# A change to a kernel

A Trainium2 kernel in raw Bass. Each change is traced through the code before it is run; then its result is given, and at the end why.

## The inputs

From the reference program:

~~~python
D_MODEL = 1024
BATCH = 1
SEQ = 256
DEPTH = 1
HEAD_DIM = 64
N_HEADS = D_MODEL // HEAD_DIM
N_HEADS_MOBA = N_HEADS // 2
N_HEADS_DIL = N_HEADS - N_HEADS_MOBA
MOBA_BLOCK = 256
MOBA_TOPK = 3
Q_BLOCK = 128
DILATED_BRANCHES = ((128, 1), (512, 4), (2048, 16))
D_FF = ((8 * D_MODEL // 3 + 255) // 256) * 256
ROPE_THETA = 10000.0
RMS_EPS = 1e-6
NEG_INF = -1e30
ATTN_SCALE = 1.0 / math.sqrt(HEAD_DIM)
kernel_name = "hybrid_moba_dilated_parallel_heads"
_drawn_inputs = setup_inputs
def setup_inputs(seed: int = 0) -> dict:
    key = jax.random.key(seed)
    ks = jax.random.split(key, 12)
    f32 = jnp.float32
    x = jax.random.normal(ks[0], (BATCH, SEQ, D_MODEL), f32)
    attn_norm = 1.0 + 0.02 * jax.random.normal(ks[1], (D_MODEL,), f32)
    w_in = jax.random.normal(ks[2], (D_MODEL, 3 * D_MODEL), f32) * D_MODEL ** -0.5
    moba_out_norm = 1.0 + 0.02 * jax.random.normal(ks[3], (N_HEADS_MOBA * HEAD_DIM,), f32)
    dil_out_norm = 1.0 + 0.02 * jax.random.normal(ks[4], (N_HEADS_DIL * HEAD_DIM,), f32)
    w_out = jax.random.normal(ks[5], (D_MODEL, D_MODEL), f32) * D_MODEL ** -0.5
    ffn_norm = 1.0 + 0.02 * jax.random.normal(ks[6], (D_MODEL,), f32)
    w_gate = jax.random.normal(ks[7], (D_MODEL, D_FF), f32) * D_MODEL ** -0.5
    w_up = jax.random.normal(ks[8], (D_MODEL, D_FF), f32) * D_MODEL ** -0.5
    w_down = jax.random.normal(ks[9], (D_FF, D_MODEL), f32) * D_FF ** -0.5
    final_norm = 1.0 + 0.02 * jax.random.normal(ks[10], (D_MODEL,), f32)
    return {"x": x, "attn_norm": attn_norm, "w_in": w_in,
            "moba_out_norm": moba_out_norm, "dil_out_norm": dil_out_norm,
            "w_out": w_out, "ffn_norm": ffn_norm, "w_gate": w_gate,
            "w_up": w_up, "w_down": w_down, "final_norm": final_norm}
def setup_inputs(seed=0):
    import zlib
    import numpy as np
    out = dict(_drawn_inputs(seed))
    spreads = {}
    factors = {'moba_out_norm': 5.565, 'dil_out_norm': 5.325, 'ffn_norm': 4.907, 'final_norm': 2.935}
    for name, (base, spread) in spreads.items():
        noise = np.random.default_rng([zlib.crc32(name.encode()), seed]).standard_normal(out[name].shape)
        drawn = base * np.exp(spread * noise) if base else spread * noise
        out[name] = __import__('jax').numpy.asarray(drawn.astype(out[name].dtype))
    for name, factor in factors.items():
        out[name] = (out[name] * factor).astype(out[name].dtype)
    return out
~~~

## The kernel

This version passes the check below. Parts that the changes do not touch are left out, as marked.

~~~python
import concourse.bass as bass
from concourse import mybir
from contextlib import ExitStack
SEQ, D_MODEL, HEAD_DIM, D_FF = 256, 1024, 64, 2816
EPS = 1e-6
MEAN_SCALE = D_MODEL ** -0.5
P = 128
SH = SEQ // P
KT = D_MODEL // P
NB = 512
GW = D_MODEL // 2
GH = GW // HEAD_DIM
HPAIRS = GH // 2
WARM = 8
SINGLES = KT
RING = 12
QUAD = 4
NQ = RING // QUAD
FC = 256
NCH = D_FF // FC
FT = FC // P
QKV_BLOCKS = 6 * KT
# ... lines 23 to 28 left out
FIRST_QUADS = 2
OUT_BLOCKS = KT * D_MODEL // NB
GU_BLOCKS = KT
DOWN_BLOCKS = FT * D_MODEL // NB
STEP_BLOCKS = GU_BLOCKS + DOWN_BLOCKS
FFN0 = QKV_BLOCKS + OUT_BLOCKS
STEP1 = FFN0 + GU_BLOCKS
# ... lines 36 to 53 stand in the diff
MASK_W = P + SEQ
C_END = C_MASK + 2 * MASK_W
G_ATTN, G_MIX, G_FFN, G_END = 0, KT, 2 * KT, 3 * KT
FRONT_W = 480
# ... lines 58 to 152 left out
def build(nc, x, first, weights, gains, final_norm, table, out):
# ... lines 154 to 156 left out
    with ctx:
        def sb(name, shape, dt=f32):
# ... lines 159 to 165 stand in the diff
        x_hi = sb("x_hi", [P, KT, SEQ], f32r)
# ... lines 167 to 174 stand in the diff
        rope_b = sb("rope_b", [P, GW])
# ... lines 176 to 190 stand in the diff
        rsum_squares = sb("rsum_squares", [P, 2 * SH, SQ])
        rsums = sb("rsums", [P, 2, SH, GH])
        gain = sb("gain", [P, G_END])
        warm_out = sb("warm_out", [P, 2])
# ... lines 195 to 198 left out
        rstd = sb("rstd", [P, 10])
# ... lines 200 to 203 left out
        turned_sums = nc.dram_tensor("turned_sums", (2 * SH, SQ, P), f32, kind="Internal")
        o_squares, o_halves = rot[:, 1, 0, :], rot[:, 1, 1, 0:SEQ]
# ... lines 206 to 212 stand in the diff
            first_dst.append(room[:, word:word + width])
            for k in row_blocks:
                first_x[k] = room[:, word:word + SEQ]
                word += SEQ
            for b in blocks:
# ... lines 218 to 227 stand in the diff
        in_x = [sem(f"in_x{s}") for s in range(SH)]
        x0_hi = sem("x0_hi")
# ... lines 230 to 237 left out
        hi_ready = sem("hi_ready")
        lo_ready = sem("lo_ready")
        hi_single = sem("hi_single")
        lo_single = sem("lo_single")
        blk_done = sem("blk_done")
        xt_pe = sem("xt_pe")
        xt_hi = sem("xt_hi")
        xt_lo = sem("xt_lo")
# ... lines 246 to 251 left out
        in_p = [sem(f"in_p{i}") for i in range(LANDINGS)]
# ... lines 253 to 256 left out
        scored = sem("scored")
        max_ready = sem("max_ready")
        exp_done = sem("exp_done")
        valued = sem("valued")
# ... lines 261 to 265 left out
        o_squared = sem("o_squared")
# ... lines 267 to 270 left out
        ot_lo = sem("ot_lo")
        sq_done = sem("sq_done")
        consts_ready = sem("consts_ready")
# ... lines 274 to 287 stand in the diff
        fin_ready = sem("fin_ready")
        fin_dve = sem("fin_dve")
# ... lines 290 to 296 left out
        def _(sp):
            def pair(q, pos, h):
                first = 2 * h
                sp.dma_start(raw[:, pos * QUAD + first:pos * QUAD + first + 2, :].rearrange("p b n -> p (b n)"),
                             weights[bass.ds(q - FIRST_QUADS, 1), :, first * NB:(first + 2) * NB]
                             .rearrange("q p n -> (q p) n")).then_inc(raw_full[2 * pos + h], 16)
# ... lines 303 to 315 left out
            for pos in range(1, NQ):
                for h in range(2):
                    sp.wait_ge(lo_ready, 2 * pos + h + 1)
                    pair(NQ + pos, pos, h)
            sp.dma_start(tab[:, C_MASK:C_END], table[:, C_MASK:C_END]).then_inc(in_mask, 16)
            def ring_quad(r, pos):
                for h in range(2):
# ... lines 323 to 335 stand in the diff
                             rsum_squares[:, n, :]).then_inc(out_sums[n], 16)
            def sums_back(n):
                sp.wait_ge(out_sums[n], 16)
                if n < SH:
                    sp.wait_ge(turned, 6)
                else:
                    sp.wait_ge(o_ready, n - 1)
# ... lines 343 to 345 left out
            def item(it):
                kind, n = it
                if kind == "place":
# ... lines 349 to 351 left out
                    for i in range(JS):
                        sp.dma_start(*place(n, i)).then_inc(in_p[n % LANDINGS], 16)
# ... lines 354 to 357 left out
            for r in range(2, HR):
                for pos in range(NQ):
# ... lines 360 to 379 stand in the diff
            sp.wait_ge(fin_dve, 2)
            sp.dma_start(out[0, P:2 * P, NB:2 * NB], normed[:, 1, 1, :]).then_inc(out_sent, 16)
# ... lines 382 to 389 stand in the diff
            def x_turn(j):
                dst = bank[4 + j]
                for a in range(2):
                    for s in range(SH):
                        kt = 2 * j + a
                        ins = pe.transpose(dst[:, a * SEQ + s * P:a * SEQ + (s + 1) * P],
                                           xs[:, s, kt * P:(kt + 1) * P], ident)
                ins.then_inc(xt_pe, 1)
            def item(it):
                kind = it[0]
                if kind == "turn":
                    _, g, qk_i, s = it
# ... lines 402 to 529 left out
            for i in range(QKV_BLOCKS, FFN0, QUAD):
                for h in range(SH * QUAD):
                    out_block(i + h % QUAD, h // QUAD)
# ... lines 533 to 601 stand in the diff
                        pe.wait_ge(lo_ready, FFN0 // 2 + k // 2 + 1)
# ... lines 603 to 609 stand in the diff
                    first_chunk(k, s)
                if k == 1:
                    item(("ffnturn", 2))
                    item(("ffnturn", 3))
# ... lines 614 to 624 stand in the diff
            act.wait_ge(warm_ready, 1)
            act.activation(warm_out[:, 0:1], warm[:, 0:1], ACT.Exp)
            def ring_loads(p):
                return 16 * (p // (RING // 2) + (0 if p % (RING // 2) < SINGLES // 2 else 1))
            def split_hi(slot, pos, loads, done):
                act.wait_ge(raw_full[pos], loads)
                if done is not None:
                    act.wait_ge(blk_done, done)
                act.activation(w_hi[:, slot:slot + 2, :], raw[:, slot:slot + 2, :], ACT.Copy).then_inc(hi_ready, 1)
# ... lines 634 to 636 left out
            def split_pair(p):
                split_hi(2 * p % RING, p % (RING // 2), ring_loads(p), 2 * p - 10 if p >= RING // 2 else None)
# ... lines 639 to 674 left out
            def item(it):
# ... lines 676 to 725 left out
                elif kind == "place":
# ... lines 727 to 730 left out
                    for i in range(JS):
                        act.dma_start(*place(T, i)).then_inc(in_p[T % LANDINGS], 16)
# ... lines 733 to 736 left out
            for i in range(FFN0):
                for it in ACT_PLAN.get(i, []):
# ... lines 739 to 786 stand in the diff
                sum_squares(xs[:, s, cols], cols.stop - cols.start, dst[:, 8 + s:9 + s], MEAN_SCALE)
            def finish(n):
                act.wait_ge(rstd_ready, rstd_count["final"])
                act.wait_ge(gained, n + 1)
                act.activation(normed[:, 0, n, :], normed[:, 0, n, :], ACT.Copy,
                               scale=rstd[:, 8:9]).then_inc(fin_ready, 1)
# ... lines 793 to 804 left out
        def _(dve):
            dve.memset(warm[:], 0.0).then_inc(warm_ready, 1)
            dve.memset(rsums[:], 1.0).then_inc(inverted, 1)
            def split_lo(slot, ready):
                dve.wait_ge(hi_ready, ready)
                dve.tensor_tensor(w_lo[:, slot:slot + 2, :], raw[:, slot:slot + 2, :],
                                  w_hi[:, slot:slot + 2, :].bitcast(f32), ALU.subtract).then_inc(lo_ready, 1)
            def split_pair(p):
                split_lo(2 * p % RING, p + 1)
# ... lines 814 to 859 left out
            def item(it):
# ... lines 861 to 934 left out
                elif kind == "residual":
                    g, n = it[1] // 2, it[1] % 2
                    dve.wait_ge(blk_done, QKV_BLOCKS + 8 * g + 4 * n + 4)
                    for s in range(SH):
# ... lines 939 to 941 left out
                        cols = xs[:, s, n * NB:(n + 1) * NB]
                        dve.scalar_tensor_tensor(cols, bank[2 * n + s][:], rstd[:, 2 + 2 * g + s:3 + 2 * g + s], cols,
                                                 ALU.mult, ALU.add).then_inc(res_done, 1)
                elif kind == "ffnturn":
                    ffn_turn(it[1])
            for i in range(FFN0):
                for it in DVE_PLAN.get(i, []):
# ... lines 949 to 1005 stand in the diff
                dve.tensor_tensor(xs[:, s, at], src[:, cols], xs[:, s, at], ALU.add).then_inc(res_done, 1)
            def with_gain(s, n, cols, done):
                at = slice(n * NB + cols.start, n * NB + cols.stop)
                dve.wait_ge(res_done, done)
# ... lines 1010 to 1028 stand in the diff
            dve.tensor_tensor_reduce(out=normed[:, 1, 1, right], in0=last, in1=last, scale=1.0 / D_MODEL,
                                     scalar=ms[:, 0:1], op0=ALU.mult, op1=ALU.add,
                                     accum_out=ms[:, 1:2]).then_inc(ms_end, 1)
            dve.wait_ge(rstd_ready, rstd_count["final"] + 1)
            dve.scalar_tensor_tensor(normed[:, 1, 1, right], last, rstd[:, 9:10], gain_out[:, NB + NH:2 * NB],
                                     ALU.mult, ALU.mult).then_inc(fin_dve, 1)
# ... lines 1035 to 1038 left out
        def _(pool):
# ... lines 1040 to 1060 left out
            def add_squares(n):
# ... lines 1062 to 1065 left out
                pool.tensor_tensor(o_sums[:, n % 2, :], o_halves[:, 0:P], o_halves[:, P:SEQ],
                                   ALU.add).then_inc(o_added, 1)
            def inverse_rms_of_o(g):
                c = slice(2 + 2 * g, 4 + 2 * g)
                pool.wait_ge(o_msq, g + 1)
                pool.tensor_tensor(rstd[:, c], msq[:, c], neg_half[:, c], ALU.pow).then_inc(rstd_ready, 1)
            for g in range(2):
                add_squares(2 * g)
# ... lines 1074 to 1079 stand in the diff
def kernel(**inputs):
    import numpy as np
# ... lines 1082 to 1107 left out
    get = {n: np.ascontiguousarray(a) for n, a in inputs.items()}
    def quads(w):
        return [np.concatenate(list(w[i:i + QUAD]), axis=1) for i in range(0, len(w), QUAD)]
# ... lines 1111 to 1120 left out
    def gate_up(c):
        cols = np.arange(c * FC, (c + 1) * FC)
        if c < NCH - 1:
# ... lines 1124 to 1131 stand in the diff
    loads += down(NCH - 1)
    x = get["x"]
    x_turned = x[0].T.reshape(KT, P, SEQ)
    first = np.concatenate([np.concatenate([x_turned[k] for k in row_blocks] + [qkv[b] for b in blocks], axis=1).reshape(-1)
# ... lines 1136 to 1147 left out
~~~

## The check

Each version is built for the chip and then run in the instruction-level simulator with its race detector on. The run must end, and the outputs must be finite and agree with the reference within bounds. A version can fail by a data race, a semaphore race, a deadlock, NaN or inf, wrong values, a read of memory that it has not written, or a refusal by the build. The simulator fills memory that was never written with NaN and refuses most reads of bytes that still belong to an earlier tile. The race detector takes semaphore waits and drains, with what follows from them, as order. Queue order serves between TensorE's matmuls and transposes, except in the row-tile case below; on another engine it does not order a compute instruction's write after an earlier compute instruction's read, whatever the distance. It also counts as data races, when nothing orders them, two engines on one PSUM bank and 32-partition quadrant, reads included; two matmuls from different row tiles of one tiling mode into one bank and quadrant; and two Pool instructions in which different Q7 cores both read or both write the same 16 partitions, the cores being counted from each operand's start partition. A wait on an engine's compute instruction covers its earlier compute instructions. Most reads of SBUF or PSUM bytes last written under another tensor's name are refused, padding included.

## Change 1, to the kernel above

~~~diff
--- before.py
+++ after.py
@@ -36,18 +36,28 @@
 LAG_HI, LAG_LO = 2, 4
 BLOCKS = FFN0 + NCH * STEP_BLOCKS
 PAIRS = BLOCKS // 2
-HR = (STEP1 + STEP_BLOCKS) // RING
-HI0, LO0 = (STEP1 + RING - LAG_HI) // 2, (STEP1 + RING - LAG_LO) // 2
+G_PAIRS = GU_BLOCKS // 2
+STEP1_PAIR = STEP1 // 2
+HR = STEP1 // RING
 EARLY_HI = (RING + QUAD) // 2
 TURN_BANK = (4, 5), (4, 6)
 VALUE_BANK = 7, 6
 SCORE_BANKS = (4, 5), (4, 5), (6, 7)
 NH = NB // 2
 SC_TILES = 6
+RAW_B12, RAW_B11, RAW_B21, RAW_B22, RAW_P, RAW_Q, RAW_R, RAW_S = range(8)
+H_A11, H_A22, H_A12, H_G, H_E, H_F, H_H = range(7)
+X_A21, X_A11, X_A22, X_A12 = range(4)
+FORMS_A, FORMS_B = range(RAW_B11, RAW_P + 1), range(RAW_Q, RAW_S + 1)
+PRODUCTS = {1: (H_A11, RAW_B11), 2: (H_A12, RAW_B21), 3: (H_H, RAW_B22), 4: (H_A22, RAW_S),
+            5: (H_E, RAW_P), 6: (H_F, RAW_R), 7: (H_G, RAW_Q)}
+PRODUCT_BANK = {1: 0, 2: 1, 5: 2, 3: 3, 7: 6, 6: 7, 4: 5}
+GU_BANK = 4
 COLUMNS = (0, 0), (0, 1), (1, 0), (1, 1), (0, 2), (1, 2)
 QKV_AT = {gw: n for n, gw in enumerate(COLUMNS)}
 SQUARES, LANDINGS = 3, 6
 ROOM = (LANDINGS + SQUARES) * NB + 2 * D_MODEL
+DRAW = ROOM - 8 * NB
 SQ = 32
 JS = P // SQ
 C_ID, C_KEYS, C_ROPE, C_MASK = 0, P, 2 * P, 2 * P + 2 * SH * HEAD_DIM
@@ -159,7 +169,7 @@
             return ctx.enter_context(nc.sbuf_tensor(name, shape, dt))
         def sem(name):
             return ctx.enter_context(nc.semaphore(name))
-        sb("front", [P, FRONT_W])
+        front = sb("front", [P, FRONT_W])
         raw = sb("raw", [P, RING, NB])
         w_hi = sb("w_hi", [P, RING, NB], f32r)
         w_lo = sb("w_lo", [P, RING, NB], f32r)
@@ -167,8 +177,8 @@
         x_lo = sb("x_lo", [P, KT, SEQ], f32r)
         o_hi = sb("o_hi", [P, KT, SEQ], f32r)
         o_lo = sb("o_lo", [P, KT, SEQ], f32r)
-        h_hi = sb("h_hi", [P, FT * SH, P], f32r)
-        h_lo = sb("h_lo", [P, FT * SH, P], f32r)
+        h_hi = sb("h_hi", [P, 2, 8, P], f32r)
+        h_lo = sb("h_lo", [P, 2, 8, P], f32r)
         xs = sb("xs", [P, SH, D_MODEL])
         rot = sb("rot", [P, 2, SH, GW])
         rope_a = sb("rope_a", [P, GW])
@@ -176,15 +186,15 @@
         vals = sb("vals", [P, 2, SH, GW])
         qkT_hi = sb("qkT_hi", [P, 2, HPAIRS, SEQ], f32r)
         qkT_lo = sb("qkT_lo", [P, 2, HPAIRS, SEQ], f32r)
-        qkT_first = sb("qkT_first", [P, 2, HPAIRS, P])
+        qkT_first = vals[:, 1, :, :].rearrange("p a (h s) -> p a h s", h=HPAIRS)
         probs = sb("probs", [P, 4, NB])
         room = sb("room", [P, ROOM])
         landed = room[:, 0:LANDINGS * NB].rearrange("p (l i c) -> p l i c", l=LANDINGS, i=JS)
         p_squares = room[:, LANDINGS * NB:ROOM - 2 * SH * GW].rearrange("p (l i c) -> p l i c", l=SQUARES, i=JS)
         o_sb = room[:, ROOM - 2 * SH * GW:ROOM].rearrange("p (g s d) -> p g s d", g=2, s=SH)
-        junk = sb("junk", [P, D_MODEL], bf16)
+        junk = probs[:, 0, :].bitcast(bf16)
         warm = sb("warm", [P, NB], bf16)
-        rotary = sb("rotary", [P, SH, 2 * HEAD_DIM])
+        rotary = front[:, 0:SH * 2 * HEAD_DIM].rearrange("p (s d) -> p s d", s=SH)
         tab = sb("tab", [P, C_END])
         neg_max = sb("neg_max", [P, 2, SH, GH])
         sums = sb("sums", [P, 2, SH, GH])
@@ -206,7 +216,21 @@
         o_sums = rot[:, 1, 1, SEQ:GW].rearrange("p (s t) -> p s t", s=SH)
         hid, silu = rope_a[:].rearrange("p (s f) -> p s f", s=SH), rope_b[:].rearrange("p (s f) -> p s f", s=SH)
         gain_out = vals[:, 0, :, :].rearrange("p s d -> p (s d)")
-        squares, h_turned = p_squares[:, 0, :, :], landed[:, 0, :, :]
+        h_turned, squares = landed[:, 0, :, :], landed[:, 1, :, :]
+        h_sums = room[:, 2 * NB:3 * NB].rearrange("p (x i b) -> p x i b", x=4, b=SQ)
+        up = room[:, 3 * NB:4 * NB].rearrange("p (s f) -> p s f", s=SH)
+        part_p1, part_u, part_w, part_v = probs[:, 1, :], probs[:, 2, :], probs[:, 3, :], room[:, 4 * NB:5 * NB]
+        down_raw = room[:, DRAW:ROOM].rearrange("p (b n) -> p b n", n=NB)
+        down_hi = o_hi[:].rearrange("p a s -> p (a s)").rearrange("p (b n) -> p b n", n=NB)
+        down_lo = o_lo[:].rearrange("p a s -> p (a s)").rearrange("p (b n) -> p b n", n=NB)
+        more_hi = qkT_hi[:].rearrange("p a h s -> p (a h s)").rearrange("p (b n) -> p b n", n=NB)
+        more_lo = qkT_lo[:].rearrange("p a h s -> p (a h s)").rearrange("p (b n) -> p b n", n=NB)
+        def gate_up_at(c, k, n):
+            if c % 2 == 0:
+                return tuple(w[:, QUAD + k:QUAD + k + n, :] for w in (w_hi, w_lo))
+            if k < QUAD:
+                return tuple(w[:, k:k + n, :] for w in (w_hi, w_lo))
+            return tuple(w[:, k - QUAD:k - QUAD + n, :] for w in (more_hi, more_lo))
         first_dst, first_x, first_w, word = [], {}, {}, 0
         for row_blocks, blocks in FIRST_LOADS:
             width = len(row_blocks) * SEQ + len(blocks) * NB
@@ -218,10 +242,8 @@
                 first_w[b] = room[:, word:word + NB]
                 word += NB
         bank = [ctx.enter_context(nc.psum_tensor(f"bank{i}", [P, NB], f32)) for i in range(8)]
-        hidden = [h[:].rearrange("p x (i b) -> p x i b", b=SQ) for h in (h_hi, h_lo)]
         placed = h_turned.rearrange("p i (x b) -> p x i b", b=SQ)
-        turned_out = squares.rearrange("p j (t s b) -> p (j t) s b", t=FT, s=SH)
-        hidden_last = (o_hi[:, 0:FT, :].rearrange("p a s -> p (a s)"), o_lo[:, 0:FT, :].rearrange("p a s -> p (a s)"))
+        turned_out = squares.rearrange("p j (t s b) -> p s (j t) b", t=FT, s=SH)
         ident = tab[:, C_ID:C_ID + P]
         ident_ja = tab[:, C_KEYS:C_KEYS + P]
         raw_full = [sem(f"raw_full{i}") for i in range(RING // 2)]
@@ -274,14 +296,26 @@
         msq_step = sem("msq_step")
         rstd_ready = sem("rstd_ready")
         res_done = sem("res_done")
-        gu_half = sem("gu_half")
-        silu_done = sem("silu_done")
+        gu_done = sem("gu_done")
+        evacuated = sem("evacuated")
         hid_ready = sem("hid_ready")
         hid_turned = sem("hid_turned")
         in_h = sem("in_h")
         ht_pe = sem("ht_pe")
         ht_hi = sem("ht_hi")
         ht_lo = sem("ht_lo")
+        h_sum = sem("h_sum")
+        last_hi = sem("last_hi")
+        last_lo = sem("last_lo")
+        in_down = sem("in_down")
+        w_sum = sem("w_sum")
+        down_hi_ready = sem("down_hi_ready")
+        down_lo_ready = sem("down_lo_ready")
+        down_done = sem("down_done")
+        part_done = sem("part_done")
+        p1_copied = sem("p1_copied")
+        combined = sem("combined")
+        combined_pool = sem("combined_pool")
         end_done = sem("end_done")
         ms_end = sem("ms_end")
         gained = sem("gained")
@@ -323,13 +357,27 @@
                     sp.wait_ge(lo_ready, r * (RING // 2) + (2 * pos + h + 1 - RING // 2))
                     pair(r * NQ + pos, pos, h)
             def place_squares(c):
-                sp.wait_ge(hid_turned, c * SH + SH)
-                if isinstance(c, int) and c == 0:
+                sp.wait_ge(hid_turned, c + 1)
+                if c == 0:
                     sp.wait_ge(valued, SC_TILES)
                 else:
-                    sp.wait_ge(ht_lo, c)
+                    sp.wait_ge(ht_lo, 2 * c - 1)
                 for i in range(JS):
                     sp.dma_start(h_turned[:, i, :], squares[i * SQ:(i + 1) * SQ, :, :]).then_inc(in_h, 16)
+            def gate_up_pair(c, j):
+                sp.wait_ge(lo_ready, STEP1_PAIR + (c - 2) * G_PAIRS + j + 1 if c > 1 else STEP1_PAIR - RING // 2 + j + 1)
+                pair((STEP1 + (c - 1) * STEP_BLOCKS) // QUAD + j // 2, j // 2, j % 2)
+            def down_blocks(c):
+                if c == 0:
+                    sp.wait_ge(valued, SC_TILES)
+                    sp.wait_ge(ot_lo, 2 * SH)
+                    sp.wait_ge(o_squared, 2 * SH)
+                else:
+                    sp.wait_ge(down_lo_ready, 2 * c - 1)
+                    sp.wait_ge(w_sum, 3 * c)
+                q = (STEP1 + c * STEP_BLOCKS + GU_BLOCKS) // QUAD
+                sp.dma_start(down_raw[:, 0:QUAD, :].rearrange("p b n -> p (b n)"),
+                             weights[q - FIRST_QUADS, :, :]).then_inc(in_down, 16)
             def sums_out(n):
                 sp.wait_ge(rsum_ready, n + 1)
                 sp.dma_start(turned_sums[n, :, :].rearrange("c (i a) -> i c a", a=SQ),
@@ -360,20 +408,26 @@
                     ring_quad(r, pos)
                     for it in PLACE.get((r, pos), ()):
                         item(it)
-            ring_quad(HR, 0)
-            ring_quad(HR, 1)
-            place_squares(0)
-            ring_quad(HR, 2)
-            with sp.Fori(1, BLOCKS // RING - HR) as c:
-                ring_quad(c + HR, 0)
-                place_squares(c)
-                ring_quad(c + HR, 1)
-                ring_quad(c + HR, 2)
-            for q in range(BLOCKS // RING * NQ, BLOCKS // QUAD):
-                for h in range(2):
-                    sp.wait_ge(lo_ready, 2 * q + h - 5)
-                    pair(q, q % NQ, h)
-            place_squares(NCH - 2)
+            for j in range(G_PAIRS):
+                gate_up_pair(1, j)
+            down_blocks(0)
+            for j in range(G_PAIRS):
+                gate_up_pair(2, j)
+            for h in range(2):
+                sp.wait_ge(lo_ready, STEP1_PAIR - 2 + h + 1)
+                pair(BLOCKS // QUAD - 1, 2, h)
+            def step(c):
+                place_squares(c - 1)
+                if c + 2 < NCH:
+                    gate_up_pair(c + 2, 0)
+                    gate_up_pair(c + 2, 1)
+                    gate_up_pair(c + 2, 2)
+                if c < NCH - 1:
+                    down_blocks(c)
+                if c + 2 < NCH:
+                    gate_up_pair(c + 2, 3)
+            for c in range(1, NCH):
+                step(c)
             for n in range(2):
                 sp.wait_ge(fin_ready, n + 1)
                 sp.dma_start(out[0, 0:P, n * NB:(n + 1) * NB], normed[:, 0, n, :]).then_inc(out_sent, 16)
@@ -382,8 +436,9 @@
             sp.wait_ge(out_sent, 16 * 2 * SH)
         @block.tensor
         def _(pe):
-            def three_pass(dst, a_hi, a_lo, slot, first, last, cols=slice(0, NB)):
-                w1, w2 = w_hi[:, slot, cols], w_lo[:, slot, cols]
+            def three_pass(dst, a_hi, a_lo, slot, first, last):
+                return three_products(dst, a_hi, a_lo, w_hi[:, slot, :], w_lo[:, slot, :], first, last)
+            def three_products(dst, a_hi, a_lo, w1, w2, first, last):
                 pe.matmul(dst, a_hi, w1, start=first, stop=False)
                 pe.matmul(dst, a_hi, w2, start=False, stop=False)
                 return pe.matmul(dst, a_lo, w1, start=False, stop=last)
@@ -533,69 +588,81 @@
                     if h % 2:
                         for it in PE_PLAN.get(i + h // 2, []):
                             item(it)
-            def gate_up(k, s, slot):
+            def gate_up(c, k, s):
                 cols = slice(s * P, (s + 1) * P)
-                ins = three_pass(bank[4 + s][:], x_hi[:, k, cols], x_lo[:, k, cols], slot, k == 0, k == KT - 1)
-                if s == SH - 1:
-                    ins.then_inc(blk_done, 1)
-                elif k == KT - 1:
-                    ins.then_inc(gu_half, 1)
+                w1, w2 = gate_up_at(c, k, 1)
+                dst = bank[GU_BANK + s if c < 2 else GU_BANK]
+                ins = three_products(dst[:], x_hi[:, k, cols], x_lo[:, k, cols], w1[:, 0, :], w2[:, 0, :],
+                                     k == 0, k == KT - 1)
+                if k == KT - 1:
+                    ins.then_inc(gu_done, 1)
+            def gate_up_half(c, s, h):
+                for k in range(QUAD * h, QUAD * h + QUAD):
+                    if s == 0 and k % 2 == 0:
+                        pe.wait_ge(lo_ready, STEP1_PAIR + (c - 1) * G_PAIRS + k // 2 + 1)
+                    gate_up(c, k, s)
+            def product(c, n, w1, w2):
+                h, _ = PRODUCTS[n]
+                return three_products(bank[PRODUCT_BANK[n]][:], h_hi[:, c % 2, h, :], h_lo[:, c % 2, h, :], w1, w2,
+                                      c == 0, c == NCH - 2 and n not in (2, 3, 4))
+            def down_first(c, order=(1, 2, 5, 3)):
+                pe.wait_ge(down_lo_ready, 2 * c + 1)
+                pe.wait_ge(ht_lo, 2 * c + 2)
+                for n in order:
+                    at = PRODUCTS[n][1] - FORMS_A[0]
+                    ins = product(c, n, down_hi[:, at, :], down_lo[:, at, :])
+                ins.then_inc(down_done, 1)
+            def down_second(c, order=(7, 6, 4)):
+                pe.wait_ge(down_lo_ready, 2 * c + 2)
+                for n in order:
+                    if c == 0 and n == 4:
+                        pe.wait_ge(evacuated, 4)
+                    at = PRODUCTS[n][1] - FORMS_B[0]
+                    ins = product(c, n, down_hi[:, at, :], down_lo[:, at, :])
+                ins.then_inc(down_done, 1)
             def turn_last_hidden():
-                pe.wait_ge(hid_ready, NCH * 2)
-                pe.wait_ge(xt_lo, 2 * KT)
+                pe.wait_ge(hid_ready, NCH)
+                pe.wait_ge(evacuated, 2 * NCH)
                 for t in range(FT):
                     for s in range(SH):
-                        ins = pe.transpose(bank[6][:, (t * SH + s) * P:(t * SH + s + 1) * P],
+                        ins = pe.transpose(bank[GU_BANK][:, (t * SH + s) * P:(t * SH + s + 1) * P],
                                            hid[:, s, t * P:(t + 1) * P], ident)
                 ins.then_inc(ht_pe, 1)
-            end_parts = [o[:, 0:FT, :].rearrange("p a (s b) -> p (a s) b", b=P) for o in (o_hi, o_lo)]
-            def down_part(parts, t, n, s, slot, first, last):
-                return three_pass(bank[2 * n + s][:], parts[0][:, t * SH + s, :], parts[1][:, t * SH + s, :],
-                                  slot + 2 * t + n, first, last)
-            def down(c, pair0, slot0, first):
+            def last_downs():
+                c = NCH - 2
+                pe.wait_ge(down_lo_ready, 2 * c + 2)
+                pe.wait_ge(ht_lo, 2 * c + 2)
+                for n in (6, 7):
+                    at = PRODUCTS[n][1] - FORMS_B[0]
+                    product(c, n, more_hi[:, at, :], more_lo[:, at, :]).then_inc(part_done, 1)
+                for n in (1, 5):
+                    at = PRODUCTS[n][1] - FORMS_A[0]
+                    product(c, n, down_hi[:, at, :], down_lo[:, at, :]).then_inc(part_done, 1)
+                turn_last_hidden()
+                for n in (2, 3):
+                    at = PRODUCTS[n][1] - FORMS_A[0]
+                    product(c, n, down_hi[:, at, :], down_lo[:, at, :])
+                at = PRODUCTS[4][1] - FORMS_B[0]
+                product(c, 4, more_hi[:, at, :], more_lo[:, at, :])
+                pe.wait_ge(lo_ready, STEP1_PAIR + (NCH - 1) * G_PAIRS + 2)
+                pe.wait_ge(last_lo, 1)
+                def plain(dst, t, s, n, cols, first, last):
+                    x = t * SH + s
+                    return three_products(dst[:, cols], h_hi[:, 0, x, :], h_lo[:, 0, x, :],
+                                          w_hi[:, 2 * t + n, cols], w_lo[:, 2 * t + n, cols], first, last)
+                whole = slice(0, NB)
+                for s, n, to in ((0, 0, PRODUCT_BANK[4]), (0, 1, GU_BANK), (1, 0, PRODUCT_BANK[2])):
+                    for t in range(FT):
+                        ins = plain(bank[to], t, s, n, whole, to == GU_BANK and t == 0, t == FT - 1)
+                    ins.then_inc(end_done, 1)
                 for t in range(FT):
-                    pe.wait_ge(lo_ready, pair0 + (t + 1))
-                    if t == 0:
-                        pe.wait_ge(ht_lo, c + 1)
-                    for n in range(2):
-                        for s in range(SH):
-                            ins = down_part((h_hi, h_lo), t, n, s, slot0, first and t == 0, False)
-                        ins.then_inc(blk_done, 1)
-            def last_downs():
-                old, new = (h_hi, h_lo), end_parts
-                pe.wait_ge(lo_ready, PAIRS - 2)
-                pe.wait_ge(ht_lo, NCH - 1)
-                for t, n, s in ((0, 0, 0), (0, 0, 1), (0, 1, 0)):
-                    down_part(old, t, n, s, GU_BLOCKS, False, False)
-                turn_last_hidden()
-                for t, n, s in ((1, 0, 0), (1, 1, 0), (1, 0, 1)):
-                    down_part(old, t, n, s, GU_BLOCKS, False, False)
-                pe.wait_ge(lo_ready, PAIRS)
-                pe.wait_ge(ht_lo, NCH)
-                for s, n in ((0, 0), (0, 1), (1, 0)):
-                    for t in range(FT):
-                        ins = down_part(new, t, n, s, 0, False, t == FT - 1)
-                    ins.then_inc(end_done, 1)
-                for cols, dst in ((slice(0, NH), bank[3]), (slice(NH, NB), bank[7])):
-                    for i, (parts, t) in enumerate((p, t) for p in (old, new) for t in range(FT)):
-                        slot = (GU_BLOCKS if parts is old else 0) + 2 * t + 1
-                        ins = three_pass(dst[:, cols], parts[0][:, t * SH + 1, :], parts[1][:, t * SH + 1, :], slot,
-                                         dst is bank[7] and i == 0, i == 2 * FT - 1, cols)
-                    ins.then_inc(end_done, 1)
-            def step(c, first=False, last=False):
-                pair0 = c * (STEP_BLOCKS // 2) + (STEP1 - STEP_BLOCKS) // 2
-                for h in range(2):
-                    for s in range(SH):
-                        if h == 0:
-                            pe.wait_ge(hid_ready, c * 2 + (s - 1))
-                        for k in range(QUAD * h, QUAD * h + QUAD):
-                            if s == 0 and k % 2 == 0:
-                                pe.wait_ge(lo_ready, pair0 + (k // 2 + 1))
-                            gate_up(k, s, k)
-                if last:
-                    last_downs()
-                else:
-                    down(c - 1, pair0 + GU_BLOCKS // 2, GU_BLOCKS, first)
+                    ins = plain(bank[PRODUCT_BANK[3]], t, 1, 1, slice(0, NH), False, t == FT - 1)
+                ins.then_inc(end_done, 1)
+                pe.wait_ge(p1_copied, 1)
+                pe.wait_ge(combined, 5)
+                for t in range(FT):
+                    ins = plain(bank[PRODUCT_BANK[1]], t, 1, 1, slice(NH, NB), t == 0, t == FT - 1)
+                ins.then_inc(end_done, 1)
             def first_chunk(k, s):
                 if s == 0:
                     if k % 2 == 0:
@@ -603,7 +670,7 @@
                     pe.wait_ge(xt_lo, KT + k + 1)
                 if k == 0 and s == 1:
                     pe.wait_ge(xt_lo, KT + 4)
-                gate_up(k, s, (FFN0 + k) % RING)
+                gate_up(0, k, s)
             pe.wait_ge(xt_lo, KT + 2)
             for k in range(QUAD):
                 for s in range(SH):
@@ -614,11 +681,27 @@
             for s in range(SH):
                 for k in range(QUAD, KT):
                     first_chunk(k, s)
+            for h in range(2):
+                for s in range(SH):
+                    if h == 0:
+                        pe.wait_ge(evacuated, s + 1)
+                    gate_up_half(1, s, h)
             pe.wait_ge(res_done, 8)
-            step(1, first=True)
-            with pe.Fori(2, NCH - 1) as c:
+            down_first(0)
+            def step(c):
+                pe.wait_ge(evacuated, 2 * c if c > 2 else 3)
+                for h in range(2):
+                    gate_up_half(c, 0, h)
+                down_second(c - 2)
+                pe.wait_ge(evacuated, 2 * c + 1)
+                for h in range(2):
+                    gate_up_half(c, 1, h)
+                if c < NCH - 1:
+                    down_first(c - 1)
+                else:
+                    last_downs()
+            for c in range(2, NCH):
                 step(c)
-            step(NCH - 1, last=True)
         @block.scalar
         def _(act):
             act.dma_start(gain[:], gains[:, :]).then_inc(in_gain, 16)
@@ -739,48 +822,92 @@
                     item(it)
                 if i % 2 and (i - 1 + RING - LAG_HI) // 2 >= EARLY_HI:
                     split_pair((i - 1 + RING - LAG_HI) // 2)
-            def gated(c, done, first, halves=range(SH)):
-                if first:
+            def gate_up_hi(c, j):
+                p = STEP1_PAIR + (c - 1) * G_PAIRS + j
+                act.wait_ge(raw_full[j], ring_loads(STEP1_PAIR + j) + 16 * (c - 1))
+                if c == 1:
+                    act.wait_ge(blk_done, FFN0)
+                else:
+                    act.wait_ge(gu_done, 2 * c - 2)
+                act.activation(gate_up_at(c, 2 * j, 2)[0], raw[:, 2 * j:2 * j + 2, :], ACT.Copy).then_inc(hi_ready, 1)
+            def evacuate(c, s):
+                if c == 0 and s == 0:
                     act.wait_ge(rstd_ready, rstd_count["ffn"])
-                for s in halves:
-                    act.wait_ge(*((blk_done, done) if s else (gu_half, c + 1)))
-                    if not first:
-                        act.wait_ge(hid_ready, c * 2 + (s - 1))
-                    act.activation(silu[:, s, :], bank[4 + s][:, 0:FC], ACT.Silu,
-                                   scale=rstd[:, 6 + s:7 + s]).then_inc(silu_done, 1)
+                    act.wait_ge(valued, SC_TILES)
+                act.wait_ge(gu_done, 2 * c + s + 1)
+                if c and s == 0:
+                    act.wait_ge(hid_ready, c)
+                src = bank[GU_BANK + s if c < 2 else GU_BANK]
+                act.activation(silu[:, s, :], src[:, 0:FC], ACT.Silu, scale=rstd[:, 6 + s:7 + s])
+                act.activation(up[:, s, :], src[:, FC:2 * FC], ACT.Copy,
+                               scale=rstd[:, 6 + s:7 + s]).then_inc(evacuated, 1)
             def hidden_hi(c):
-                act.wait_ge(in_h, c * 16 * JS + 16 * JS)
-                act.activation(hidden[0], placed, ACT.Copy).then_inc(ht_hi, 1)
+                act.wait_ge(in_h, (c + 1) * 16 * JS)
+                if c >= 2:
+                    act.wait_ge(down_done, 2 * c - 2)
+                act.activation(h_hi[:, c % 2, H_A11:H_A12 + 1, :].rearrange("p x (i b) -> p x i b", b=SQ),
+                               placed[:, X_A11:X_A12 + 1, :, :], ACT.Copy).then_inc(ht_hi, 1)
+            def hidden_sums_hi(c):
+                act.wait_ge(h_sum, 3 * c + 3)
+                act.activation(h_hi[:, c % 2, H_G:H_H + 1, :].rearrange("p x (i b) -> p x i b", b=SQ),
+                               h_sums, ACT.Copy).then_inc(ht_hi, 1)
+            def down_first_hi(c):
+                act.wait_ge(w_sum, 3 * c + 1)
+                act.wait_ge(*((down_done, 2 * c) if c else (blk_done, FFN0)))
+                act.activation(down_hi, down_raw[:, FORMS_A[0]:FORMS_A[-1] + 1, :], ACT.Copy).then_inc(down_hi_ready, 1)
+            def down_second_hi(c):
+                act.wait_ge(w_sum, 3 * c + 3)
+                if c < NCH - 2:
+                    act.wait_ge(down_done, 2 * c + 1)
+                    to = down_hi
+                else:
+                    act.wait_ge(gu_done, 2 * c + 2)
+                    to = more_hi
+                act.activation(to[:, 0:len(FORMS_B), :], down_raw[:, FORMS_B[0]:FORMS_B[-1] + 1, :],
+                               ACT.Copy).then_inc(down_hi_ready, 1)
+            def last_down_hi(j):
+                act.wait_ge(raw_full[G_PAIRS + j], ring_loads(FFN0 // 2 + 2 + j) + 16)
+                act.wait_ge(gu_done, 2 * NCH - 2)
+                act.activation(w_hi[:, 2 * j:2 * j + 2, :], raw[:, 8 + 2 * j:10 + 2 * j, :], ACT.Copy).then_inc(hi_ready, 1)
             def last_hidden_hi():
                 act.wait_ge(ht_pe, 1)
-                act.activation(hidden_last[0], bank[6][:], ACT.Copy).then_inc(ht_hi, 1)
-            split_pair(37)
+                act.activation(h_hi[:, 0, 0:FT * SH, :].rearrange("p x b -> p (x b)"), bank[GU_BANK][:],
+                               ACT.Copy).then_inc(last_hi, 1)
+            gate_up_hi(1, 1)
             item(("ffnturn", 2))
             item(("ffnturn", 3))
             residual_squares(1)
             act.activation(warm_out[:, 1:2], warm[:, 0:1], ACT.Silu)
-            split_pair(38)
-            split_pair(39)
-            gated(0, STEP1, True, [0])
-            split_pair(40)
-            gated(0, STEP1, True, [1])
+            gate_up_hi(1, 2)
+            gate_up_hi(1, 3)
+            evacuate(0, 0)
+            evacuate(0, 1)
             act.dma_start(gain_out, final_norm.partition_broadcast(P)).then_inc(in_gout, 16)
-            def step(c, pairs):
-                def split(m):
-                    if m < pairs:
-                        p = HI0 + m
-                        split_hi(2 * p % RING, p % (RING // 2), c * 16 + (ring_loads(p) - 16),
-                                 c * STEP_BLOCKS + (2 * (HI0 + m) - 10 - STEP_BLOCKS))
-                split(0)
+            def step(c):
+                if c > 1:
+                    down_second_hi(c - 2)
+                if c < NCH - 1:
+                    gate_up_hi(c + 1, 0)
+                    gate_up_hi(c + 1, 1)
                 hidden_hi(c - 1)
-                for m in range(1, 4):
-                    split(m)
-                gated(c, c * STEP_BLOCKS + (STEP1 - STEP_BLOCKS + GU_BLOCKS), False)
-                split(4)
-                split(5)
-            with act.Fori(1, NCH - 1) as c:
-                step(c, 6)
-            step(NCH - 1, PAIRS - HI0 - (NCH - 2) * STEP_BLOCKS // 2)
+                hidden_sums_hi(c - 1)
+                if c == 1:
+                    down_first_hi(0)
+                evacuate(c, 0)
+                if c > 1:
+                    down_first_hi(c - 1)
+                if c < NCH - 1:
+                    gate_up_hi(c + 1, 2)
+                    gate_up_hi(c + 1, 3)
+                else:
+                    down_second_hi(c - 1)
+                    last_down_hi(0)
+                    last_down_hi(1)
+                evacuate(c, 1)
+            for c in range(1, NCH):
+                step(c)
+            act.wait_ge(part_done, 3)
+            act.activation(part_p1, bank[PRODUCT_BANK[1]][:], ACT.Copy).then_inc(p1_copied, 1)
             last_hidden_hi()
             def end_squares(s, cols, dst, done):
                 act.wait_ge(res_done, done)
@@ -949,57 +1076,111 @@
                     item(it)
                 if i % 2 and (i - 1 + RING - LAG_LO) // 2 >= SINGLES // 2:
                     split_pair((i - 1 + RING - LAG_LO) // 2)
-            def multiply(c, halves=range(SH), first=False):
-                for s in halves:
-                    dve.wait_ge(silu_done, c * 2 + (s + 1))
-                    if not first:
-                        dve.wait_ge(hid_turned, c * 2 + (s - 1))
-                    dve.scalar_tensor_tensor(hid[:, s, :], bank[4 + s][:, FC:2 * FC], rstd[:, 6 + s:7 + s],
-                                             silu[:, s, :], ALU.mult, ALU.mult).then_inc(hid_ready, 1)
-            def turn_squares(c, first=False):
-                for s in range(SH):
-                    dve.wait_ge(hid_ready, c * 2 + (s + 1))
-                    if s == 0:
-                        if first:
-                            for T in range(2 * SC_TILES - SQUARES, 2 * SC_TILES):
-                                dve.wait_ge(in_p[T % LANDINGS], (T // LANDINGS + 1) * 16 * JS)
-                        else:
-                            dve.wait_ge(in_h, c * 16 * JS)
-                    dve.transpose(turned_out[:, :, s, :], hid[:, s, :].rearrange("p (x a) -> p x a", a=SQ)
-                                  ).then_inc(hid_turned, 1)
+            def gate_up_lo(c, j):
+                dve.wait_ge(hi_ready, STEP1_PAIR + (c - 1) * G_PAIRS + j + 1)
+                hi, lo = gate_up_at(c, 2 * j, 2)
+                dve.tensor_tensor(lo, raw[:, 2 * j:2 * j + 2, :], hi.bitcast(f32), ALU.subtract).then_inc(lo_ready, 1)
+            def multiply(c):
+                dve.wait_ge(evacuated, 2 * c + 2)
+                dve.tensor_tensor(hid, up, silu, ALU.mult).then_inc(hid_ready, 1)
+            def turn_squares(c):
+                dve.wait_ge(hid_ready, c + 1)
+                if c == 0:
+                    dve.wait_ge(valued, SC_TILES)
+                else:
+                    dve.wait_ge(in_h, c * 16 * JS)
+                dve.transpose(turned_out, hid.rearrange("p s (x a) -> p s x a", a=SQ)).then_inc(hid_turned, 1)
+            def hidden_sums(c):
+                dve.wait_ge(in_h, (c + 1) * 16 * JS)
+                dve.tensor_tensor(h_sums[:, 0:2, :, :], placed[:, X_A21, :, :].unsqueeze(1).to_broadcast([P, 2, JS, SQ]),
+                                  placed[:, X_A11:X_A22 + 1, :, :], ALU.subtract).then_inc(h_sum, 1)
+                dve.wait_ge(h_sum, 3 * c + 1)
+                dve.tensor_tensor(h_sums[:, H_F - H_G, :, :], placed[:, X_A11, :, :], h_sums[:, H_E - H_G, :, :],
+                                  ALU.subtract).then_inc(h_sum, 1)
+                dve.wait_ge(h_sum, 3 * c + 2)
+                dve.tensor_tensor(h_sums[:, H_H - H_G, :, :], placed[:, X_A12, :, :], h_sums[:, H_F - H_G, :, :],
+                                  ALU.subtract).then_inc(h_sum, 1)
             def hidden_lo(c):
-                dve.wait_ge(ht_hi, c + 1)
-                dve.tensor_tensor(hidden[1], placed, hidden[0].bitcast(f32), ALU.subtract).then_inc(ht_lo, 1)
+                dve.wait_ge(ht_hi, 2 * c + 1)
+                for x, n, src in ((H_A11, 3, placed[:, X_A11:X_A12 + 1, :, :]), (H_G, 4, h_sums)):
+                    if x:
+                        dve.wait_ge(ht_hi, 2 * c + 2)
+                    hi, lo = (h[:, c % 2, x:x + n, :].rearrange("p x (i b) -> p x i b", b=SQ) for h in (h_hi, h_lo))
+                    dve.tensor_tensor(lo, src, hi.bitcast(f32), ALU.subtract).then_inc(ht_lo, 1)
+            def down_sums(c):
+                dve.wait_ge(in_down, 16 * c + 16)
+                dve.tensor_tensor(down_raw[:, RAW_P:RAW_Q + 1, :], down_raw[:, RAW_B11:RAW_B22 + 1:2, :],
+                                  down_raw[:, RAW_B12, :].unsqueeze(1).to_broadcast([P, 2, NB]), ALU.add).then_inc(w_sum, 1)
+                dve.wait_ge(w_sum, 3 * c + 1)
+                dve.tensor_tensor(down_raw[:, RAW_R, :], down_raw[:, RAW_P, :], down_raw[:, RAW_B22, :],
+                                  ALU.add).then_inc(w_sum, 1)
+                dve.wait_ge(w_sum, 3 * c + 2)
+                dve.tensor_tensor(down_raw[:, RAW_S, :], down_raw[:, RAW_R, :], down_raw[:, RAW_B21, :],
+                                  ALU.add).then_inc(w_sum, 1)
+            def down_first_lo(c):
+                dve.wait_ge(down_hi_ready, 2 * c + 1)
+                dve.tensor_tensor(down_lo, down_raw[:, FORMS_A[0]:FORMS_A[-1] + 1, :], down_hi.bitcast(f32),
+                                  ALU.subtract).then_inc(down_lo_ready, 1)
+            def down_second_lo(c):
+                dve.wait_ge(down_hi_ready, 2 * c + 2)
+                hi, lo = (down_hi, down_lo) if c < NCH - 2 else (more_hi, more_lo)
+                dve.tensor_tensor(lo[:, 0:len(FORMS_B), :], down_raw[:, FORMS_B[0]:FORMS_B[-1] + 1, :],
+                                  hi[:, 0:len(FORMS_B), :].bitcast(f32), ALU.subtract).then_inc(down_lo_ready, 1)
+            def last_down_lo(j):
+                dve.wait_ge(hi_ready, STEP1_PAIR + (NCH - 1) * G_PAIRS + j + 1)
+                at = slice(2 * j, 2 * j + 2)
+                dve.tensor_tensor(w_lo[:, at, :], raw[:, 8 + 2 * j:10 + 2 * j, :], w_hi[:, at, :].bitcast(f32),
+                                  ALU.subtract).then_inc(lo_ready, 1)
             def last_hidden_lo():
-                dve.wait_ge(ht_hi, NCH)
-                dve.tensor_tensor(hidden_last[1], bank[6][:], hidden_last[0].bitcast(f32),
-                                  ALU.subtract).then_inc(ht_lo, 1)
-            split_pair(36)
+                dve.wait_ge(last_hi, 1)
+                hi, lo = (h[:, 0, 0:FT * SH, :].rearrange("p x b -> p (x b)") for h in (h_hi, h_lo))
+                dve.tensor_tensor(lo, bank[GU_BANK][:], hi.bitcast(f32), ALU.subtract).then_inc(last_lo, 1)
+            gate_up_lo(1, 0)
             item(("ffnturn", 2))
             item(("ffnturn", 3))
-            split_pair(37)
-            split_pair(38)
-            multiply(0, [0], first=True)
-            split_pair(39)
-            multiply(0, [1], first=True)
-            turn_squares(0, first=True)
-            def step(c, pairs, last=False):
-                def split(m):
-                    if m < pairs:
-                        split_lo(2 * (LO0 + m) % RING, c * (STEP_BLOCKS // 2) + (LO0 + m + 1 - STEP_BLOCKS // 2))
-                split(0)
+            gate_up_lo(1, 1)
+            gate_up_lo(1, 2)
+            gate_up_lo(1, 3)
+            multiply(0)
+            turn_squares(0)
+            def step(c):
+                if c > 1:
+                    down_second_lo(c - 2)
+                if c < NCH - 1:
+                    gate_up_lo(c + 1, 0)
+                    gate_up_lo(c + 1, 1)
+                hidden_sums(c - 1)
+                down_sums(c - 1)
                 hidden_lo(c - 1)
-                for m in range(1, 4):
-                    split(m)
+                if c < NCH - 1:
+                    gate_up_lo(c + 1, 2)
+                down_first_lo(c - 1)
+                if c < NCH - 1:
+                    gate_up_lo(c + 1, 3)
+                else:
+                    down_second_lo(c - 1)
+                    last_down_lo(0)
+                    last_down_lo(1)
                 multiply(c)
-                if not last:
+                if c < NCH - 1:
                     turn_squares(c)
-                split(4)
-                split(5)
-            with dve.Fori(1, NCH - 1) as c:
-                step(c, 6)
-            step(NCH - 1, PAIRS - LO0 - (NCH - 2) * STEP_BLOCKS // 2, last=True)
+            for c in range(1, NCH):
+                step(c)
+            p1, p5, p6, p7 = (bank[PRODUCT_BANK[n]][:] for n in (1, 5, 6, 7))
+            c11, c22 = xs[:, 1, 0:NB], xs[:, 0, NB:2 * NB]
+            dve.wait_ge(part_done, 2)
+            dve.tensor_tensor(c22, p7, c22, ALU.add).then_inc(combined, 1)
+            dve.wait_ge(p1_copied, 1)
+            dve.tensor_tensor(part_u, p6, part_p1, ALU.subtract).then_inc(combined, 1)
+            dve.wait_ge(combined, 2)
+            dve.tensor_tensor(part_w, p7, part_u, ALU.add).then_inc(combined, 1)
             last_hidden_lo()
+            dve.wait_ge(part_done, 4)
+            dve.tensor_tensor(part_v, p5, part_u, ALU.add).then_inc(combined, 1)
+            dve.tensor_tensor(c11, p1, c11, ALU.add).then_inc(combined, 1)
+            dve.wait_ge(combined, 4)
+            dve.tensor_tensor(c22, c22, part_v, ALU.add).then_inc(combined, 1)
+            dve.wait_ge(combined, 6)
             def add_end(s, n, cols, done, src):
                 at = slice(n * NB + cols.start, n * NB + cols.stop)
                 dve.wait_ge(end_done, done)
@@ -1010,19 +1191,21 @@
                 dve.tensor_tensor(normed[:, s, n, cols], xs[:, s, at], gain_out[:, at], ALU.mult).then_inc(gained, 1)
             full, left, right = slice(0, NB), slice(0, NH), slice(NH, NB)
             dve.wait_ge(in_gout, 16)
-            add_end(0, 0, full, 1, bank[0])
+            dve.wait_ge(combined_pool, 1)
+            add_end(0, 0, full, 1, bank[PRODUCT_BANK[4]])
             with_gain(0, 0, full, 9)
-            add_end(0, 1, full, 2, bank[2])
+            add_end(0, 1, full, 2, bank[GU_BANK])
             with_gain(0, 1, full, 10)
-            add_end(1, 0, full, 3, bank[1])
+            add_end(1, 0, full, 3, bank[PRODUCT_BANK[2]])
             with_gain(1, 0, full, 11)
-            add_end(1, 1, left, 4, bank[3])
-            add_end(1, 1, right, 4, bank[3])
+            dve.wait_ge(combined_pool, 2)
+            add_end(1, 1, left, 4, bank[PRODUCT_BANK[3]])
+            add_end(1, 1, right, 4, bank[PRODUCT_BANK[3]])
             with_gain(1, 1, left, 12)
             dve.wait_ge(sq_done, 10)
             dve.tensor_scalar(ms[:, 0:1], ssq[:, 9:10], ssq2[:, 9:10], EPS, ALU.add, ALU.add).then_inc(ms_end, 1)
             dve.wait_ge(res_done, 13)
-            add_end(1, 1, right, 5, bank[7])
+            add_end(1, 1, right, 5, bank[PRODUCT_BANK[1]])
             last = xs[:, 1, NB + NH:2 * NB]
             dve.wait_ge(res_done, 14)
             dve.wait_ge(ms_end, 1)
@@ -1074,6 +1257,11 @@
                 add_squares(2 * g + 1)
                 inverse_rms_of_o(g)
             inverse_rms_of_parts((6, 8), 4, 6)
+            c21, c12 = xs[:, 0, 0:NB], xs[:, 1, NB:2 * NB]
+            pool.wait_ge(combined, 3)
+            pool.tensor_tensor(c21, c21, part_w, ALU.subtract).then_inc(combined_pool, 1)
+            pool.wait_ge(combined, 4)
+            pool.tensor_tensor(c12, c12, part_v, ALU.add).then_inc(combined_pool, 1)
             inverse_rms_of_parts((8, 9), 7, 8)
             pool.wait_ge(ms_end, 2)
             pool.tensor_tensor(rstd[:, 9:10], ms[:, 1:2], neg_half[:, 9:10], ALU.pow).then_inc(rstd_ready, 1)
@@ -1124,8 +1312,8 @@
             cols = cols.reshape(FT, SQ, JS).transpose(2, 0, 1).reshape(-1)
         return quads(np.concatenate([get["w_gate"][:, cols], get["w_up"][:, cols]], axis=1).reshape(KT, P, NB))
     def down(c):
-        w = get["w_down"][c * FC:(c + 1) * FC].reshape(FT, P, 2, NB).transpose(0, 2, 1, 3)
-        return quads(w.reshape(FT * 2, P, NB))
+        w = get["w_down"][c * FC:(c + 1) * FC].reshape(FT, P, 2, NB).transpose(0, 2, 1, 3).reshape(FT * 2, P, NB)
+        return quads(w[[1, 0, 2, 3]] if c < NCH - 1 else w)
     loads += gate_up(0)
     for c in range(1, NCH):
         loads += gate_up(c) + down(c - 1)
~~~

### Trace

1. The hunks in order.
 - Constants: `STEP1_PAIR`=36, `G_PAIRS`=4, `HR`=6, seven `PRODUCTS` in banks 0,1,2,3,6,7,5, `GU_BANK`=4, `DRAW`.
 - Buffers: `h_hi`/`h_lo` grow to [P,2,8,P]. `qkT_first` moves into `vals`, `junk` into `probs`, `rotary` into `front`.
 - Views: `squares`, `h_sums`, `up`, `part_v` and `down_raw` in `room`; `down_hi/lo` in `o_hi/lo`; `more_hi/lo` in `qkT`.
 - New semaphores `gu_done`, `evacuated`, `h_sum`, `w_sum`, `down_*`, `part_done`, `combined` and others.
 - SP: unrolled loads. PE: seven products per chunk. ACT: evacuation and hi parts. DVE: sums and lo parts. Pool: one `subtract` and one `add` into `xs`. Host: `w[[1, 0, 2, 3]]`.

2. Space in bytes: front 1920; raw, w_hi, w_lo 73728; x and o pairs 32768; h pair 16384; xs 8192; rot 8192; ropes 4096; vals 8192; qkT pair 16384; probs 8192; room 26624; warm 1024; tab 5120; small named ones 1040. The sum is 211856, against about 208 KiB (about 212,800). `normed` is declared in left-out lines. As a separate 8192-byte tensor it would have put the old total (5120 lower) over the limit, so it is a view. The slack of about 1,000 bytes leaves room for a few 40-byte columns. It closes, narrowly.

3. `room`: `DRAW` = 6656-4096 = 2560 words. `h_turned` 0, `squares` 512, `h_sums` 1024, `up` 1536, `part_v` 2048, `down_raw` 2560..6656 are disjoint. `down_raw[0:4]` lies over landing 5 and the `p_squares`; slots 4..7 lie over `o_sb`. `down_blocks(0)` waits `valued` 6, `ot_lo` 4 and `o_squared` 4. `evacuate(0,0)` and `turn_squares(0)` also wait `valued` 6. The old code relied on that same count for landing 0, which holds tile 6, so it counts more than single tiles. Closed as far as printed.

4. Algebra. `placed` x is t*2+s, so x0 is (s0,t0), named A21; x1=(s1,t0)=A11; x2=(s0,t1)=A22; x3=A12. Row 1 therefore means s=1, matching `c11 = xs[:, 1, 0:NB]` and `c21` in s=0. G=A21-A11, E=A21-A22, F=A11-E, H=A12-F. The host order gives B12,B11,B21,B22; P=B11+B12, Q=B22+B12, R=P+B22, S=R+B21.
 u=p6-p1. w=p7+u = -A21B11+A22(B11+B12+B22), and p4-w = A21B11+A22B21, which is C21. v=p5+u = A11(B12+B22)-A21B22+A22B22; p7+v = C22; p3+v = A11B12+A12B22 = C12; p1+p2 = C11. Every sign agrees with the `subtract`/`add` lines.

5. Does the last chunk land in the right banks? (0,0) goes onto p4's bank 5, (1,0) onto p2's bank 1, left (1,1) onto p3's bank 3, all with start False. (0,1) restarts bank 4 and the right half restarts bank 0. The `add_end` calls name the same banks. Bank 0 is restarted only after `p1_copied` 1 and `combined` 5, the latter being the `c11` add. Closed.

6. Load indices: `gate_up_pair(c,j)` takes quad 18+3(c-1)+j//2, `down_blocks(c)` takes 20+3c, the last is 48 of 49. `raw_full[j]` for c=1 needs ring_loads(37)=96, plus 16 per chunk; `raw_full[4]` needs 96+16=112 for its seventh load. These match. ACT's main loop splits pair 36 at i=63 ((62+10)//2), so starting with `gate_up_hi(1, 1)` is right; DVE's loop ends at 35, so `gate_up_lo(1, 0)` is right. `lo_ready` ends at 36+40+2=78, PE's final wait.

7. Weight buffers. Even chunks use w slots 4..11, odd ones w 0..3 and `more`. `gate_up_hi(c,·)` waits `gu_done` 2c-2, chunk c-2 complete. The last down weights enter w 0..3 after `gu_done` 20 (chunk 9), and `down_second_hi(9)` enters `more` after the same 20. Closed.

8. Banks 4 and 5. Chunk 1 waits `evacuated` 1 and 2. Chunk 2 waits 3 for bank 4, later chunks 2c; s=1 waits 2c+1. Product 4 first enters bank 5 after `evacuated` 4. Banks 0..3 wait `res_done` 8; banks 6,7 follow `xt_lo` 16. No overlap of engines there.

9. h buffers. `hidden_hi(c)` waits `down_done` 2c-2, which is second(c-2) in the order first0=1, second0=2, first1=3. Chunk 10's parts enter buffer 0, last used by chunk 8, whose second products precede `turn_last_hidden`; chunk 9 is in buffer 1. Closed.

10. Same-engine writes after reads on DVE. Does `down_sums(c)` overwrite Q while `down_second_lo(c-1)` still reads it? `hidden_sums(c)` stands between with `dve.wait_ge(h_sum, 3 * c + 2)`, a wait on DVE's own later instruction, covering the read. P is covered because `in_down` follows `down_lo_ready`. Does `multiply(c)` overwrite `hid` under `turn_squares(c-1)`, now that the `hid_turned` wait is gone? `hidden_sums(c-1)` waits `in_h`, whose DMA waited `hid_turned` c. Are `h_sums` rewritten under `hidden_lo(c-1)`, with `place_squares` waiting only `ht_lo` 2c-1? That DMA also waits `hid_turned` c+1, after `hidden_lo(c-1)`. All close.

11. Same-engine reads after writes: R waits `w_sum` 3c+1, S waits 3c+2, F and H wait `h_sum`; u, w and v wait on `p1_copied` and `combined` 2; the second `c22` add waits 4. The Trainium skill's VectorE page says the DRAIN does not make this safe without a semaphore; each has one.

12. Deadlock, middle trip c=5. ACT: second_hi(3) needs first(3), done in PE step 4; guhi(6,0..1) needs `gu_done` 10, chunk 4; the hidden parts need `in_h` and `h_sum`; evacuate(5,0) needs gu(5,0), whose lo parts came in step 4; first_hi(4) needs `down_done` 8 = second(3), which PE runs after gu(5,0). DVE's gulo(6,2) waits behind that but has already issued the sums and `ht_lo`. SP's third pair waits gulo(6,2), then the down load waits first_lo(4). No cycle. Last trip: ACT reaches `last_down_hi` and then `evacuate(10,1)` after `gu_done` 22; PE's `evacuated` 21 came earlier. At c=1 only `gu_done` 2, `in_h` 64 and `w_sum` 1 are needed; all arrive.

13. Ending: `part_done` 1..4 are p6,p7,p1,p5. DVE reads banks 6,7 after 2, ACT reads bank 0 after 3, DVE reads it after `p1_copied` and 4. Pool reads only SBUF (`xs`, `part_w`, `part_v`) after `combined` 3 and 4; `add_end` waits `combined_pool`. Pool's preceding job (6,8) does not depend on `combined`. Closed.

14. Operands: the broadcasts and `placed` slices have at most three free dims; the 4-D `dve.transpose` keeps 32-wide inner blocks of `hid` in the same layout as before. `down_hi` is 4 blocks = 2048 words, exactly `o_hi`; `junk` is 1024 bf16 in 512 words; `rotary` is 256 of 480 words.

15. The aliases `junk`/`probs` slot 0 and `qkT_first`/`vals[:, 1]` have their users in left-out lines. In the printed tail `junk` uses slot 0 and `part_p1`, `part_u` and `part_w` use 1..3. The values of group 1 come last in `COLUMNS`, which suits `qkT_first`.

16. Forecast: no fault found in the printed lines. The riskiest new access is DVE rewriting `down_raw` Q after its own read, closed by the `h_sum` wait in `hidden_sums`. What remains is the narrow space total and the two unseen aliases. The version is expected to pass.

Verdict before the run: it passes the check (chance of passing: 79 in 100).

### Result

The version passed the check. It also gave the right result on a Trainium2 chip.

## Why change 1 passed

A near version failed with a data race:

~~~text
RaceCondition: Single-core race (core 0)
WRITE(w_hi) without proper synchronization with prior op READ(w_hi) which is PE instruction #545, but this WRITE is only synchronized with PE instructions through #542.
Prior Instruction I-1036 :  PE Matmult out=[dt.float32@bank3_set:[[512, 128], [1, 512]]] in=[dt.float32r@w_hi_set+1024:[[6144, 128], [1, 512]], dt.float32r@o_lo_set+1664:[[2048, 128], [1, 128]]] start_tensor_calc=False stop_tensor_calc=False tile_size=(128, 128) tile_position=(0, 0)  update:S[blk_done]++1
[cut]
~~~

From that version to this one:

~~~diff
--- before.py
+++ after.py
@@ -827,5 +827,5 @@
                 act.wait_ge(raw_full[j], ring_loads(STEP1_PAIR + j) + 16 * (c - 1))
                 if c == 1:
-                    act.wait_ge(scored, SC_TILES)
+                    act.wait_ge(blk_done, FFN0)
                 else:
                     act.wait_ge(gu_done, 2 * c - 2)
~~~

The tightest place is the first gate/up chunk that leaves the ring. `gate_up_hi(1, 1)` calls `gate_up_at(1, 2, 2)`, which returns `w_hi` slots 2 and 3. The last output-projection blocks, 62 and 63, read the same slots (62 % 12 = 2, 63 % 12 = 3).

The line that keeps it right is `act.wait_ge(blk_done, FFN0)`. `FFN0` is 64, so all 64 blocks have finished. `gate_up_lo(1, 1)` waits for the matching `hi_ready`, so `w_lo` inherits that order.

The near version waited `scored` for `SC_TILES` there. That count does not cover the last output blocks. Its message names a PE read of `w_hi_set+1024`, and 1024 / 512 is slot 2. The other operand, `o_lo_set+1664`, is 6 * 256 + 128: k = 6, second row half. The destination is `bank3`, and the increment is `blk_done`. This is block 62. The write is known only as a WRITE of `w_hi`, synchronized through PE #542 and not #545; it is likely `gate_up_hi(1, 1)`.

The deciding rule, a write needs a wait covering another engine's earlier read, comes from the check's message. The Trainium skill's overview likewise calls unsynchronized access by parallel engines a hazard. The chip gave the right result for the passing version; the near version on a chip is not run.

The trace in hindsight. The forecast was right, but the riskiest place was misjudged: step 16 named the Q rewrite.

Step 7 is false where it says "`gate_up_hi(c,·)` waits `gu_done` 2c-2": for c = 1 the code waits `blk_done` 64, the line the near version lacked. The trace never closed slots 2 and 3 against blocks 62 and 63.

Step 12 is false in "At c=1 only `gu_done` 2, `in_h` 64 and `w_sum` 1 are needed": ACT also waits `h_sum` 3, `blk_done` 64, `gu_done` 3 and 4, and `hid_ready` 1. All arrive.

Steps 2, 3 and 15 rested on left-out lines. The pass settles the space fit, the `valued` count, and the `junk` and `qkT_first` aliases in the check.

To carry over. When a change moves weights from a rotating ring to fixed slots, work out for the first chunk which earlier blocks last read those slots, and check that its special-case wait counts those readers.
